# A change to a kernel

A Trainium2 kernel in Tile for eight cores. Each change is traced through the code before it is run; then its result is given, and at the end why.

## The inputs

From the reference program:

~~~python
D_MODEL = 1024
BATCH = 1
SEQ = 256
DEPTH = 2
GRID_W = 64
CTX_LEN = 256
D_MIX = D_MODEL
N_HEADS_MLA = 8
QK_NOPE_DIM = 64
QK_ROPE_DIM = 32
QK_HEAD_DIM = QK_NOPE_DIM + QK_ROPE_DIM
V_HEAD_DIM = 64
Q_LORA_RANK = 384
KV_LORA_RANK = 256
D_ATTN = N_HEADS_MLA * V_HEAD_DIM
D_CONV = D_MIX // 4
CONV_WIDTH = 31
D_POOL = D_MIX // 4
POOL_WINDOWS = (2, 4, 8, 16)
POOL_GROUP_DIM = D_POOL // len(POOL_WINDOWS)
ROPE_THETA = 10000.0
Q_BLOCK = 128
OFF_Q = 0
OFF_KV = OFF_Q + Q_LORA_RANK
OFF_KR = OFF_KV + KV_LORA_RANK
OFF_CONV = OFF_KR + QK_ROPE_DIM
OFF_POOL = OFF_CONV + 2 * D_CONV
D_IN = OFF_POOL + D_POOL
N_GROUPS = 4
EXPERTS_PER_GROUP = 8
N_EXPERTS = N_GROUPS * EXPERTS_PER_GROUP
TOP_K_IN_GROUP = 2
D_EXPERT = D_MODEL // 4
LN_EPS = 1e-5
RMS_EPS = 1e-6
DEEPNORM_ALPHA = (2 * DEPTH) ** 0.25
DEEPNORM_BETA = (8 * DEPTH) ** -0.25
kernel_name = "hymba_mla_conformer_pool_hmoe_diffusion_trunk"
~~~

The reference program's inputs, by name, type and shape, before any split over the cores:

~~~text
x: bfloat16 [1, 256, 1024]
c: bfloat16 [1, 1024]
ctx: bfloat16 [1, 256, 1024]
c_ctx: bfloat16 [1024]
w_ada: bfloat16 [2, 1024, 6144]
b_ada: bfloat16 [2, 6144]
w_in: bfloat16 [2, 1024, 1440]
g_q: bfloat16 [2, 384]
w_uq: bfloat16 [2, 384, 768]
g_kv: bfloat16 [2, 256]
w_ukv: bfloat16 [2, 256, 1024]
conv_w: bfloat16 [2, 31, 256]
conv_b: bfloat16 [2, 256]
conv_ln_g: bfloat16 [2, 256]
conv_ln_b: bfloat16 [2, 256]
pool_w: bfloat16 [2, 4, 64, 64]
pool_scale: bfloat16 [2, 256]
w_out: bfloat16 [2, 1024, 1024]
ln1_g: bfloat16 [2, 1024]
ln1_b: bfloat16 [2, 1024]
w_router_group: bfloat16 [2, 1024, 4]
b_router_group: bfloat16 [2, 4]
w_router_expert: bfloat16 [2, 1024, 32]
b_router_expert: bfloat16 [2, 32]
w_gate: bfloat16 [2, 32, 1024, 256]
w_up: bfloat16 [2, 32, 1024, 256]
w_down: bfloat16 [2, 32, 256, 1024]
ln2_g: bfloat16 [2, 1024]
ln2_b: bfloat16 [2, 1024]
~~~

## The kernel

This version passes the check below. Parts that the changes do not touch are left out, as marked.

~~~python
import numpy as np
import ml_dtypes
from concourse import mybir, bass
F32 = mybir.dt.float32
BF = mybir.dt.bfloat16
ACT = mybir.ActivationFunctionType
ALU = mybir.AluOpType
AX = mybir.AxisListType
RG = [list(range(8))]
ALPHA = float(4 ** 0.25)
SCALE = float(1.0 / np.sqrt(96.0))
WINDOWS = (2, 4, 8, 16)
def input_shard_spec():
    ex = (None, ("core_a", "core_b", "hbm"), None, None)
    return {"w_gate": ex, "w_up": ex, "w_down": ex}
def _consts():
    cf = np.zeros((8, 128, 320), np.float32)
    cb = np.zeros((128, 272), np.float32)
    cs = np.zeros((32, 544), np.float32)
    ca = np.zeros((8, 64, 2048), np.float32)
    eye = np.eye(128, dtype=np.float32)
    p = np.arange(128)
    pair = (p[:, None] % 64 == p[None, :] % 64) * 0.5
    inv_freq = np.power(10000.0, -np.arange(0, 16, 2, dtype=np.float32) / 16).astype(np.float32)
    for r in range(8):
        cf[r, :, 0:128] = pair
        inv = np.zeros((128, 2, 64), np.float32)
        A = np.zeros((2, 32, 4, 8, 2, 32), np.float32)
        pos = 32 * r + np.arange(32)
        for g, w in enumerate(WINDOWS):
# ... lines 31 to 33 left out
            inv[64 * (g % 2):64 * (g % 2) + 64, g // 2, :] = np.tile(1.0 / cnt, 2)[None, :]
            t = np.arange(256)
            M = ((t[:, None] >= lo[None]) & (t[:, None] <= hi[None])).astype(np.float32)
# ... lines 37 to 41 left out
        row, col = pos // 64, pos % 64
        def ang(q):
            a = q.astype(np.float32)[:, None] * inv_freq[None]
            return np.concatenate([a, a], -1)
        an = np.concatenate([ang(row), ang(col)], -1)
        cos, sin = np.cos(an), np.sin(an)
        sgn = np.tile(np.concatenate([-np.ones(8), np.ones(8)]), 2)
# ... lines 49 to 54 left out
    for R in range(8):
# ... lines 56 to 61 left out
def kernel(tc, ins, outs):
# ... lines 63 to 68 left out
    pid = nc.partition_id()
    V, S, G, T = nc.vector, nc.scalar, nc.gpsimd, nc.tensor
    SYNC = mybir.DependencyInfo(mybir.DependencyClass.Sync, mybir.DependencyReason.DATA)
    from contextlib import ExitStack
    with ExitStack() as st:
        sb = st.enter_context(tc.sbuf_pool(name="sb", bufs=1))
        wmoe = st.enter_context(tc.sbuf_pool(name="wmoe", bufs=3))
        wdp = st.enter_context(tc.sbuf_pool(name="wdp", bufs=4))
# ... lines 77 to 79 left out
        def bank(dt=F32):
            return pp.tile([128, 512], F32, tag="bank", name="bank") if dt == F32 else pp.tile([128, 1024], BF, tag="bank", name="bankb")
        def exchange(dst, src, **pat):
            with tc.collective(replica_groups=RG, shared_outs=[dst], sems=1) as cc:
                (recv,) = cc.sems
                inc = cc.remote_dma_broadcast_einops(dst, src, remote_sem=recv, **pat)
                cc.wait_inc(recv, inc, acquire=[dst])
        gate = [None]
        def load(out, in_):
            i = nc.sync.dma_start(out=out, in_=in_)
            if gate[0] is not None:
                tc.add_manual_dep(i.ins, gate[0].ins.name, SYNC, reason="gate")
            return i
        crow = sb.tile([16, 128], BF, name="crow")
        load(crow[0:8, :], ins["c"].rearrange("o (k p) -> (o k) p", p=128))
        load(crow[8:16, :], ins["c_ctx"].rearrange("(k p) -> k p", p=128))
        cb = sb.tile([128, 272], BF, name="cb")
        load(cb[:], cbd[:, :])
        identb = cb[:, 0:128]
        triD = cb[:, 128:256]
        iotab = cb[:, 256:272]
        wada = [None, None]
        def load_ada(l, part):
            n, off = (256, 0) if part == 0 else (512, 2048)
            if part == 0:
                wada[l] = sb.tile([128, 8 * 768], BF, name=f"wada{l}", tag="dg")
            w = wada[l][:, 2048 * part:2048 * part + 8 * n].rearrange("p (k n) -> p k n", k=8)
            for h in range(part + 1):
                kk = slice(0, 8) if part == 0 else slice(4 * h, 4 * h + 4)
                load(w[:, kk, :], ins["w_ada"][l, :, bass.ds(pid * n + off, n)].rearrange("(k p) n -> p k n", p=128)[:, kk, :])
            b = sb.tile([1, n], BF, name=f"bada{part}{l}", tag=f"bada{part}")
            load(b[:], ins["b_ada"][l:l + 1, bass.ds(pid * n + off, n)])
            return w, b
        adaw = {}
        adaw[0, 0] = load_ada(0, 0)
        xh = sb.tile([128, 512], BF, name="xh", tag="xh")
        for h in range(2):
            for ty, nm in enumerate(("x", "ctx")):
                load(xh[64 * h + 32 * ty:64 * h + 32 * ty + 32, :],
                     ins[nm][0, bass.ds(pid * 32, 32), 512 * h:512 * h + 512])
        cs = sb.tile([32, 544], BF, name="cs")
        load(cs[:], csd[:, :])
        selT = cs[:, 0:512].rearrange("p (r t) -> p r t", r=8)
        s42 = cs[:, 512:528].rearrange("p (r t) -> p r t", r=8)
        ones4 = cs[0:1, 528:532]
        def load_win(l):
            w_in = sb.tile([128, 8, 1440], BF, name="w_in")
            src = ins["w_in"][l].rearrange("(k p) n -> p k n", p=128)
            for i in range(4):
                load(w_in[:, 2 * i:2 * i + 2, :], src[:, 2 * i:2 * i + 2, :])
            return w_in
        L = [{}, {}]
        L[0]["w_in"] = load_win(0)
        cf = sb.tile([128, 320], F32, name="cf")
        load(cf[:], cfd[bass.ds(pid, 1), :, :].rearrange("o p n -> (o p) n"))
        pairf = cf[:, 0:128]
        invc = cf[:, 128:256].rearrange("p (c t) -> p c t", c=2)
        cosT = cf[0:64, 256:288]
        sinT = cf[0:64, 288:320]
        identf_t = sb.tile([128, 128], F32, name="identf")
        V.tensor_copy(identf_t[:], identb)
        identf = identf_t[:]
        def load_small(l):
            d = L[l]
            def bc(nm, lo, np_, n, tile_):
                load(tile_[lo:lo + np_, 0:n], ins[nm][l:l + 1, 0:n].broadcast_to([np_, n]))
            gkv = sb.tile([128, 256], BF, name="gkv")
            bc("g_kv", 64, 64, 256, gkv)
            gq = sb.tile([64, 384], BF, name="gq")
            bc("g_q", 0, 64, 384, gq)
            w_uq = sb.tile([128, 3, 768], BF, name="w_uq")
            load(w_uq[:], ins["w_uq"][l].rearrange("(k p) n -> p k n", p=128))
            w_ukv = sb.tile([128, 2, 1024], BF, name="w_ukv")
            load(w_ukv[:], ins["w_ukv"][l].rearrange("(k p) n -> p k n", p=128))
            cw = sb.tile([33, 256], BF, name="cw")
            load(cw[0:31, :], ins["conv_w"][l])
            load(cw[31:32, :], ins["pool_scale"][l:l + 1, :])
            cvp = sb.tile([64, 3, 256], BF, name="cvp")
            for i, nm in enumerate(("conv_b", "conv_ln_g", "conv_ln_b")):
                load(cvp[:, i, :], ins[nm][l:l + 1, :].broadcast_to([64, 256]))
            pw = sb.tile([128, 2, 128], BF, name="pw")
            G.memset(pw[:], 0.0)
            for g in range(4):
                a = 64 * (g % 2)
                load(pw[a:a + 64, g // 2, a:a + 64], ins["pool_w"][l, g])
            d.update(w_uq=w_uq, w_ukv=w_ukv, gq=gq, gkv=gkv, cvp=cvp, cw=cw, pw=pw)
        def load_layer_b(l):
            d = L[l]
            w_out = sb.tile([128, 8, 1024], BF, name="w_out", tag="dg")
            src = ins["w_out"][l].rearrange("(k p) n -> p k n", p=128)
            for i in range(2):
                load(w_out[:, 4 * i:4 * i + 4, :], src[:, 4 * i:4 * i + 4, :])
            lnp = sb.tile([128, 4, 512], BF, name="lnp")
            for i, nm in enumerate(("ln1_g", "ln1_b", "ln2_g", "ln2_b")):
                for h in range(2):
                    load(lnp[64 * h:64 * h + 64, i, :],
                         ins[nm][l:l + 1, 512 * h:512 * h + 512].broadcast_to([64, 512]))
            wr = sb.tile([128, 8, 36], BF, name="wr")
            load(wr[:, :, 0:4], ins["w_router_group"][l].rearrange("(k p) n -> p k n", p=128))
            load(wr[:, :, 4:36], ins["w_router_expert"][l].rearrange("(k p) n -> p k n", p=128))
            rb = sb.tile([128, 36], BF, name="rb")
            load(rb[:, 0:4], ins["b_router_group"][l:l + 1, :].broadcast_to([128, 4]))
            load(rb[:, 4:36], ins["b_router_expert"][l:l + 1, :].broadcast_to([128, 32]))
            d.update(w_out=w_out, lnp=lnp, wr=wr, rb=rb)
        def load_experts(l):
            r = []
            for e in range(4):
                wgt = wmoe.tile([128, 8, 256], BF, name="wgt")
                load(wgt[:], ins["w_gate"][l, e].rearrange("(k p) n -> p k n", p=128))
                wup = wmoe.tile([128, 8, 256], BF, name="wup")
                load(wup[:], ins["w_up"][l, e].rearrange("(k p) n -> p k n", p=128))
                wdn = wdp.tile([128, 2, 1024], BF, name="wdn")
                load(wdn[:], ins["w_down"][l, e].rearrange("(k p) n -> p k n", p=128))
                r.append((wgt, wup, wdn))
            return r
        mhalf = sb.tile([128, 1], F32, name="mhalf")
        G.memset(mhalf[:], -0.5)
        def rstd_of(var, p0, p1, scale, eps, nm):
            v = wk.tile([128, 1], F32, name=nm + "v")
            V.tensor_scalar(v[p0:p1], var, float(scale), float(eps), op0=ALU.mult, op1=ALU.add)
            r = wk.tile([128, 1], F32, name=nm + "r")
            G.tensor_tensor(r[p0:p1], v[p0:p1], mhalf[p0:p1], op=ALU.pow)
            return r
        psc = bank(BF)
        T.transpose(psc[:, 0:16], crow[:], identb[0:16, 0:16])
        cT = sb.tile([128, 16], F32, name="cT")
        V.tensor_copy(cT[:], psc[:, 0:16])
        th = sb.tile([128, 16], F32, name="th")
        S.activation(th[:], cT[:], ACT.Tanh, scale=0.5)
        sl = sb.tile([128, 16], F32, name="sl")
        V.scalar_tensor_tensor(sl[:], th[:], 1.0, cT[:], op0=ALU.add, op1=ALU.mult)
        V.tensor_scalar(sl[:], sl[:], 0.5, None, op0=ALU.mult)
        sT = sb.tile([128, 8, 4], BF, name="sT")
        slv = sl[:].rearrange("p (v k) -> p k v", v=2)
        V.tensor_copy(sT[:, :, 0:2], slv)
        V.tensor_tensor(sT[:, :, 2:4], slv, sT[:, :, 0:2], op=ALU.subtract)
        adaA = [sb.tile([32, 2, 256], BF, name=f"adaA{l}", tag=f"adaA{l}") for l in range(2)]
        adaB = [sb.tile([32, 2, 512], BF, name=f"adaB{l}") for l in range(2)]
        def ada_part(l, part):
            w, b = adaw[l, part]
            n = 256 if part == 0 else 512
            src = sb.tile([4, 2, n], BF, name=f"asrc{part}{l}", tag=f"asrc{part}")
            ps = bank()
            for k in range(8):
                T.matmul(ps[0:4, 0:n], lhsT=sT[:, k, :], rhs=w[:, k, :], start=(k == 0), stop=False)
            T.matmul(ps[0:4, 0:n], lhsT=ones4, rhs=b[:], start=False, stop=True)
            S.activation(src[:, 0, :], ps[0:4, 0:n], ACT.Copy)
            V.tensor_tensor(src[:, 1, :], ps[0:4, 0:n], src[:, 0, :], op=ALU.subtract)
            exchange((adaA if part == 0 else adaB)[l][:], src[:], repeat="R p a f -> S (R p) a f")
        def mod1_feat(l):
            ps = bank()
            for v in range(2):
                for k in range(8):
                    for hl in range(2):
                        o = v * 16 + k * 2
                        T.matmul(ps[:, o:o + 2], lhsT=adaA[l][:, hl, (k % 2) * 128:(k % 2) * 128 + 128],
                                 rhs=s42[:, 4 * v + k // 2, :], start=(hl == 0), stop=(hl == 1))
            m = sb.tile([128, 2, 16], F32, name=f"mod1{l}")
            V.tensor_copy(m[:, 0, :], ps[:, 0:16])
            V.tensor_scalar(m[:, 1, :], ps[:, 16:32], 1.0, None, op0=ALU.add)
            return m
        def mod_bc(l):
            res = []
            for j in range(4):
                ps = bank()
                for h in range(2):
                    for hl in range(2):
                        T.matmul(ps[64 * h:64 * h + 64, :], lhsT=selT[:, 2 * j + h, :], rhs=adaB[l][:, hl, :],
                                 start=(hl == 0), stop=(hl == 1))
                t = sb.tile([128, 512], F32, name=f"modbc{j}")
                S.activation(t[:], ps[:], ACT.Identity, bias=(1.0 if j == 2 else 0.0))
                res.append(t)
            return res
        def prep_q(l):
            d = L[l]
            wukT = sb.tile([128, 4, 256], BF, name="wukT")
            wkc = sb.tile([128, 2, 512], BF, name="wkc", tag="Pb")
            for c in range(2):
                V.tensor_copy(wkc[:, c, :].rearrange("p (h n) -> p h n", h=8),
                              d["w_ukv"][:, c, :].rearrange("p (h n) -> p h n", h=8)[:, :, 0:64])
            psw = bank(BF)
            for pr in range(4):
                for c in range(2):
                    src = wkc[:, c, 128 * pr:128 * pr + 128]
                    T.transpose(psw[:, pr * 256 + c * 128:pr * 256 + c * 128 + 128], src, identb)
            S.activation(wukT[:].rearrange("p a b -> p (a b)"), psw[:], ACT.Copy)
            d["wukT"] = wukT
        def prep_conv(l):
            d = L[l]
            psd = bank(BF)
            for c in range(2):
                T.transpose(psd[:, c * 32:c * 32 + 32], d["cw"][0:32, c * 128:c * 128 + 128], identb[0:32, 0:32])
            cwT = sb.tile([128, 2, 32], F32, name="cwT")
            V.tensor_scalar(cwT[:, :, 0:31], psd[:, 0:64].rearrange("p (c n) -> p c n", c=2)[:, :, 0:31], 0.5, None, op0=ALU.mult)
            V.tensor_copy(cwT[:, :, 31:32], psd[:, 0:64].rearrange("p (c n) -> p c n", c=2)[:, :, 31:32])
            d["cwT"] = cwT
            diag = sb.tile([128, 2, 31, 128], BF, name="diag", tag="dg")
            for c in range(2):
                for t in range(31):
                    if t % 3 == 2:
                        S.activation(diag[:, c, t, :], identb, ACT.Copy, scale=cwT[:, c, t:t + 1])
                    else:
                        V.tensor_scalar(diag[:, c, t, :], identb, cwT[:, c, t:t + 1], None, op0=ALU.mult)
            d["diag"] = diag
        ada_part(0, 0)
        xf = sb.tile([128, 512], F32, name="xf0", tag="xx")
        S.activation(xf[:], xh[:], ACT.Copy)
        mod1 = [mod1_feat(0), None]
        UTg = sb.tile([128, 10, 256], BF, name="UTg")
        G.memset(UTg[:, 0, :], 0.0)
        G.memset(UTg[:, 9, :], 0.0)
        ktsrc = sb.tile([128, 5, 64], BF, name="ktsrc")
        G.memset(ktsrc[:, 4, :], 0.0)
        def split_ps(hi, lo, ps):
            S.activation(hi, ps, ACT.Copy)
            V.tensor_tensor(lo, ps, hi, op=ALU.subtract)
        def post_norm(xin, psy, gate, lng, lnb, nm):
            y = wk.tile([128, 512], F32, name="pn_y")
            V.tensor_tensor(y[:], psy[:], gate[:], op=ALU.mult)
            z = y
            V.scalar_tensor_tensor(z[:], xin[:], ALPHA, y[:], op0=ALU.mult, op1=ALU.add)
            stt = wk.tile([128, 6], F32, name="pn_st")
            V.bn_stats(stt[:], z[:])
            mv = wk.tile([128, 2], F32, name="pn_mv")
            V.bn_aggr(mv[:], stt[:])
            V.scalar_tensor_tensor(mv[:, 1:2], mv[:, 0:1], mv[:, 0:1], mv[:, 1:2], op0=ALU.mult, op1=ALU.add)
            ps = bank()
            T.matmul(ps[:, 0:2], lhsT=pairf, rhs=mv[:], start=True, stop=True)
            mm = wk.tile([128, 2], F32, name="pn_mm")
            V.tensor_copy(mm[:], ps[:, 0:2])
            nv = wk.tile([128, 1], F32, name="pn_nv")
# ... lines 311 to 314 left out
            o = sb.tile([128, 512], F32, name=nm, tag="xx" if nm == "x2" else nm)
            V.scalar_tensor_tensor(o[:], t[:], r[:], lnb, op0=ALU.mult, op1=ALU.add)
            return o
        def layer(l, xf, mod):
# ... lines 319 to 325 left out
            hT = sb.tile([128, 8, 2, 64], BF, name="hT", tag="hT")
            hf = wk.tile([128, 512], F32, name="hf", tag="hf")
# ... lines 328 to 332 left out
            S.activation(hT[:, :, 0, :], hfv, ACT.Copy)
            V.tensor_tensor(hT[:, :, 1, :], hfv, hT[:, :, 0, :], op=ALU.subtract)
            w = d["w_in"]
            psA, psB = bank(), bank()
            for k in range(8):
                for hl in range(2):
                    s0 = dict(start=(k == 0 and hl == 0), stop=(k == 7 and hl == 1))
                    lt = hT[:, k, hl, :]
                    ra = w[:, k, 384:960].rearrange("p (a n) -> p a n", a=2)[:, :, 0:256]
# ... lines 342 to 346 left out
            for k in range(8):
                for hl in range(2):
                    k_last = T.matmul(psK[0:64, 0:32], lhsT=hT[:, k, hl, :], rhs=w[:, k, 640:672],
                             start=(k == 0 and hl == 0), stop=(k == 7 and hl == 1))
            if not last:
                gate[0] = k_last
                load_small(0)
                adaw[0, 1] = load_ada(0, 1)
                gate[0] = None
                prep_q(0)
            ckv = psA[64:128, 0:256]
            junk = wk.tile([128, 384], F32, name="junk")
            ssk = wk.tile([128, 1], F32, name="ssk")
            S.activation(junk[64:128, 0:256], ckv, ACT.Square, accum_out=ssk[64:128])
            rk = rstd_of(ssk[64:128], 64, 128, 1.0 / 256, 1e-6, "rk")
            cn = wk.tile([128, 256], F32, name="cn")
            V.scalar_tensor_tensor(cn[64:128], ckv, rk[64:128], d["gkv"][64:128, :], op0=ALU.mult, op1=ALU.mult)
            vsrc = sb.tile([128, 512], BF, name="vsrc")
            S.activation(vsrc[64:128, 0:256], cn[64:128], ACT.Copy)
            V.tensor_tensor(vsrc[64:128, 256:512], cn[64:128], vsrc[64:128, 0:256], op=ALU.subtract)
            psk = bank()
            for c in range(2):
# ... lines 369 to 372 left out
            def rope(src3, nh, nm):
                o = wk.tile([64, nh, 32], F32, name=nm + "o")
                V.tensor_tensor(o[:], src3, cosT.unsqueeze(1).broadcast_to([64, nh, 32]), op=ALU.mult)
                r = wk.tile([64, nh, 32], F32, name=nm + "r")
# ... lines 377 to 386 left out
            kr3 = wk.tile([64, 96], BF, name="kr3")
# ... lines 388 to 393 left out
            KTg = sb.tile([128, 8, 5, 64], BF, name="KTg", tag="KD")
            exchange(KTg[:], ktsrc[:], repeat="R p a f -> S p R a f")
            Vg = sb.tile([128, 8, 512], BF, name="Vg", tag="VH")
# ... lines 397 to 399 left out
            tg = wk.tile([128, 256], F32, name="tg")
            S.activation(tg[64:128], psB[64:128, 0:256], ACT.Tanh, scale=0.5)
            u2 = wk.tile([128, 256], F32, name="u2")
# ... lines 403 to 406 left out
            utsrc = sb.tile([128, 2, 2, 64], BF, name="utsrc")
            split_ps(utsrc[:, :, 0, :], utsrc[:, :, 1, :], psu[:, 0:128].rearrange("p (c t) -> p c t", c=2))
            exchange(UTg[:, 1:9, :], utsrc[:].rearrange("p a b t -> p (a b t)"), repeat="R p f -> S p R f")
            pisrc = sb.tile([64, 512], BF, name="pisrc")
            split_ps(pisrc[:, 0:256], pisrc[:, 256:512], psB[0:64, 0:256])
            PIg = sb.tile([64, 8, 512], BF, name="PIg", tag="PY")
            exchange(PIg[:], pisrc[:], repeat="R p f -> S p R f")
            ssq = wk.tile([128, 1], F32, name="ssq")
            S.activation(junk[0:64, 0:384], psA[0:64, 0:384], ACT.Square, accum_out=ssq[0:64])
            rq = rstd_of(ssq[0:64], 0, 64, 1.0 / 384, 1e-6, "rq")
            qn = wk.tile([64, 384], F32, name="qn")
            V.scalar_tensor_tensor(qn[:], psA[0:64, 0:384], rq[0:64], d["gq"][:], op0=ALU.mult, op1=ALU.mult)
# ... lines 419 to 421 left out
            qnT = sb.tile([128, 3, 2, 64], BF, name="qnT")
# ... lines 423 to 432 left out
            qnp = sb.tile([128, 2, 4, 64], BF, name="qnp")
# ... lines 434 to 436 left out
            for k in range(3):
                for hl in range(2):
                    rr = wq[:, k, :].rearrange("p (h n) -> p h n", h=8)[:, :, 64:96]
                    T.matmul(psr2[0:64, 0:256], lhsT=qnT[:, k, hl, :], rhs=rr,
                             start=(k == 0 and hl == 0), stop=(k == 2 and hl == 1))
            qr = rope(psr2[0:64, 0:256].rearrange("p (n i) -> p n i", n=8), 8, "qr")
            pst = bank()
            for h in range(8):
                T.transpose(pst[0:32, 64 * h:64 * h + 64], qr[:, h, :], identf[0:64, 0:64])
            qrs = sb.tile([96, 2, 2, 4, 32], BF, name="qrs")
            for ty in range(2):
                pv = pst[0:32, :].rearrange("p (r b t q) -> p t b r q", r=4, b=2, t=2)[:, ty]
                S.activation(qrs[0:32, ty], pv, ACT.Copy)
                V.tensor_tensor(qrs[32:64, ty], pv, qrs[0:32, ty], op=ALU.subtract)
                S.activation(qrs[64:96, ty], pv, ACT.Copy)
            qa = []
            qas = sb.tile([128, 2, 2, 2, 2, 4, 32], BF, name="qas", tag="PT")
            for b in range(2):
                ps = bank()
# ... lines 456 to 463 left out
                for ty in range(2):
                    S.activation(t[:, 0, :, ty], pv[:, :, ty], ACT.Copy)
                    q_last = V.tensor_tensor(t[:, 1, :, ty], pv[:, :, ty], t[:, 0, :, ty], op=ALU.subtract)
                qa.append(t)
            if not last:
                prep_conv(0)
                mod[:] = mod_late(0)
                poolA = sb.tile([64, 4, 8, 64], BF, name="poolA")
                load(poolA[:], cad[bass.ds(pid, 1), :, :].rearrange("o p (g s t) -> (o p) g s t", g=4, s=8))
                L[0]["poolA"] = L[1]["poolA"] = poolA
            gate[0] = q_last
            load_layer_b(l)
            experts = load_experts(l)
            gate[0] = None
            mixT = sb.tile([128, 8, 2, 64], BF, name="mixT")
            uw = sb.tile([128, 4, 62, 2], BF, name="uw")
            for (off, a, b_, lo) in ((0, 17, 32, 0), (1, 0, 32, 15), (2, 0, 15, 47)):
                src = UTg[:, bass.ds(pid + off, 1), :].rearrange("p o (a t q) -> p (o a) q t", q=32, t=2)
                V.tensor_copy(uw[:, :, lo:lo + b_ - a, :], src[:, :, a:b_, :])
            psc = bank()
            for c in range(2):
                for t in range(31):
                    for hl in range(2):
                        T.matmul(psc[64 * hl:64 * hl + 64, 128 * c:128 * c + 128],
                                 lhsT=uw[:, 2 * c + hl, t:t + 32, :].rearrange("p q t -> p (q t)"),
                                 rhs=d["diag"][:, c, t, :], start=(t == 0), stop=(t == 30))
            cl = wk.tile([64, 256], F32, name="cl")
            V.tensor_tensor(cl[:], psc[64:128, 0:256], d["cvp"][:, 0, :], op=ALU.add)
            V.tensor_tensor(cl[:], psc[0:64, 0:256], cl[:], op=ALU.add)
            cst = wk.tile([64, 6], F32, name="cst")
            V.bn_stats(cst[:], cl[:])
            cmv = wk.tile([64, 2], F32, name="cmv")
            V.bn_aggr(cmv[:], cst[:])
            rc = rstd_of(cmv[:, 1:2], 0, 64, 1.0, 1e-5, "rc")
            V.scalar_tensor_tensor(cl[:], cl[:], cmv[:, 0:1], d["cvp"][:, 1, :], op0=ALU.subtract, op1=ALU.mult)
            V.scalar_tensor_tensor(cl[:], cl[:], rc[0:64], d["cvp"][:, 2, :], op0=ALU.mult, op1=ALU.add)
            ct = wk.tile([64, 256], F32, name="ct")
            S.activation(ct[:], cl[:], ACT.Tanh, scale=0.5)
            V.scalar_tensor_tensor(ct[:], ct[:], 1.0, cl[:], op0=ALU.add, op1=ALU.mult)
            V.tensor_scalar(ct[:], ct[:], 0.5, None, op0=ALU.mult)
            pscT = bank()
            for c in range(2):
                T.transpose(pscT[:, 64 * c:64 * c + 64], ct[:, 128 * c:128 * c + 128], identf[0:64, 0:64])
            split_ps(mixT[:, 4:6, 0, :].rearrange("p c (t q) -> p c t q", t=2), mixT[:, 4:6, 1, :].rearrange("p c (t q) -> p c t q", t=2), pscT[:, 0:128].rearrange("p (c q t) -> p c t q", c=2, t=2))
            psm = bank()
            for g in range(4):
                i = 0
                for s in range(8):
                    for hl in range(2):
                        a = 64 * (g % 2)
                        T.matmul(psm[a:a + 64, 64 * (g // 2):64 * (g // 2) + 64],
                                 lhsT=PIg[:, s, hl * 256 + g * 64:hl * 256 + g * 64 + 64], rhs=d["poolA"][:, g, s, :],
                                 start=(i == 0), stop=(i == 15))
                        i += 1
            pm = wk.tile([128, 2, 64], F32, name="pm")
            V.tensor_tensor(pm[:], psm[:, 0:128].rearrange("p (c t) -> p c t", c=2), invc, op=ALU.mult)
            pmh = wk.tile([128, 2, 2, 64], BF, name="pmh")
            S.activation(pmh[:, 0], pm[:], ACT.Copy)
            V.tensor_tensor(pmh[:, 1], pm[:], pmh[:, 0], op=ALU.subtract)
            psl = bank()
            for c in range(2):
                for hl in range(2):
                    T.matmul(psl[:, 64 * c:64 * c + 64], lhsT=d["pw"][:, c, :], rhs=pmh[:, hl, c, :],
                             start=(hl == 0), stop=(hl == 1))
            pl = wk.tile([128, 2, 64], F32, name="pl")
            for c in range(2):
                V.tensor_scalar(pl[:, c, :], psl[:, 64 * c:64 * c + 64], d["cwT"][:, c, 31:32], None, op0=ALU.mult)
            S.activation(mixT[:, 6:8, 0, :], pl[:], ACT.Copy)
            V.tensor_tensor(mixT[:, 6:8, 1, :], pl[:], mixT[:, 6:8, 0, :], op=ALU.subtract)
            Pb = sb.tile([128, 4, 512], BF, name="Pb", tag="Pb")
            G.memset(Pb[:, 2:4, :], 0.0)
            packs = [(0, 0), (0, 1)] if last else [(0, 0), (0, 1), (1, 0), (1, 1)]
            for (ty, b) in packs:
                pk = ty * 2 + b
                n = 512 if ty == 0 else 256
                ps = bank()
                i = 0
                for c in range(2):
                    for (qh, kh) in ((0, 0), (1, 0), (0, 1)):
                        rhs = KTg[:, :, c * 2 + kh, :] if ty == 0 else KTg[:, :, c * 2 + kh, 32:64]
                        T.matmul(ps[:, 0:n], lhsT=qa[b][:, qh, c, ty].rearrange("p r q -> p (r q)"), rhs=rhs,
                                 start=(i == 0), stop=False)
                        i += 1
                rhs = KTg[0:96, :, 4, :] if ty == 0 else KTg[0:96, :, 4, 32:64]
                T.matmul(ps[:, 0:n], lhsT=qrs[:, ty, b].rearrange("p r q -> p (r q)"), rhs=rhs, start=False, stop=True)
                mx = wk2.tile([128, 1], F32, name="mx")
                V.reduce_max(mx[:], ps[:, 0:n], axis=AX.X)
                nm = wk2.tile([128, 1], F32, name="nmx")
                V.tensor_scalar(nm[:], mx[:], -SCALE, None, op0=ALU.mult)
                den = wk2.tile([128, 1], F32, name="den")
                pe = wk2.tile([128, 512], BF, name="pexp")
                S.activation(pe[:, 0:n], ps[:, 0:n], ACT.Exp, scale=SCALE, bias=nm[:], accum_out=den[:])
                rden = wk2.tile([128, 1], F32, name="rden")
# ... lines 557 to 563 left out
            PT = sb.tile([128, 4, 4, 128], BF, name="PT", tag="PT")
# ... lines 565 to 574 left out
            for c in range(2):
# ... lines 576 to 581 left out
                t = sb.tile([128, 2, 4, 4, 32], BF, name=f"oT{c}", tag=f"oT{c}")
# ... lines 583 to 615 left out
            h2 = wk.tile([128, 512], F32, name="h2", tag="hf")
# ... lines 617 to 622 left out
            h2T = sb.tile([128, 2, 8, 64], BF, name="h2T", tag="hT")
            split_ps(h2T[:, 0].rearrange("p k t -> p (k t)"), h2T[:, 1].rearrange("p k t -> p (k t)"), psh[:])
            hb = sb.tile([128, 512], BF, name="hb")
# ... lines 626 to 632 left out
            lg = wk.tile([128, 36], F32, name="lg")
            V.tensor_tensor(lg[:], psg[:, 0:36], d["rb"][:], op=ALU.add)
            gm = wk.tile([128, 2], F32, name="gm")
            V.reduce_max(gm[:, 0:1], lg[:, 0:4], axis=AX.X)
            goh = wk.tile([128, 4], F32, name="goh")
            V.tensor_scalar(goh[:], lg[:, 0:4], gm[:, 0:1], -1e30, op0=ALU.is_lt, op1=ALU.mult)
            em = wk.tile([128, 4, 8], F32, name="em")
# ... lines 640 to 642 left out
            t8 = wk.tile([128, 8], F32, name="t8")
            V.max(t8[:], emf)
            selb = wk.tile([128, 32], BF, name="selb")
# ... lines 646 to 652 left out
            rkm = wk.tile([128, 32], F32, name="rkm")
            V.tensor_tensor(rkm[:], psr[:, 0:32], selb[:], op=ALU.mult)
            cmx = wk.tile([1, 2], F32, name="cmx")
            def make_sel(j):
                rk = rkm
                if j:
                    rk = wk.tile([128, 32], F32, name="rkj")
                    V.tensor_scalar(rk[:], rkm[:], -16.0 * j, None, op0=ALU.add)
                Sel = sb.tile([128, 2, 8, 2, 16], BF, name="Sel")
                for g in range(2):
                    V.tensor_tensor(Sel[:, g], rk[:].rearrange("p (r e) -> p r e", r=8)[:, :, 2 * g:2 * g + 2].unsqueeze(3).broadcast_to([128, 8, 2, 16]),
                                    iotab.unsqueeze(1).unsqueeze(1).broadcast_to([128, 8, 2, 16]), op=ALU.is_equal)
                return Sel
            def dispatch(Sel):
                srcs = sb.tile([128, 2, 8, 8, 32], BF, name="srcs", tag="VH")
                Hcs = sb.tile([128, 2, 8, 8, 32], BF, name="Hcs", tag="KD")
# ... lines 669 to 691 left out
            def combine_weights():
                gs = wk.tile([128, 2], F32, name="gs")
                gex = wk.tile([128, 4], F32, name="gex")
                V.tensor_scalar(gm[:, 1:2], gm[:, 0:1], -1.0, None, op0=ALU.mult)
                S.activation(gex[:], lg[:, 0:4], ACT.Exp, bias=gm[:, 1:2], accum_out=gs[:, 0:1])
                nv1 = wk.tile([128, 1], F32, name="nv1")
                V.tensor_scalar(nv1[:], t8[:, 0:1], -1.0, None, op0=ALU.mult)
                t2 = wk.tile([128, 2], F32, name="t2")
                S.activation(t2[:], t8[:, 0:2], ACT.Exp, bias=nv1[:], accum_out=gs[:, 1:2])
                ex = wk.tile([128, 32], F32, name="ex")
                S.activation(ex[:], emf, ACT.Exp, bias=nv1[:])
                dn = wk.tile([128, 1], F32, name="dn")
                V.tensor_tensor(dn[:], gs[:, 0:1], gs[:, 1:2], op=ALU.mult)
                V.reciprocal(dn[:], dn[:])
                cmb = wk.tile([128, 32], F32, name="cmb")
                V.tensor_tensor(cmb[:], ex[:], selb[:], op=ALU.mult)
                cmbb = wk.tile([128, 32], BF, name="cmbb")
                V.tensor_scalar(cmbb[:], cmb[:], dn[:], 0.5, op0=ALU.mult, op1=ALU.mult)
                return cmbb
            def sel_weighted(Sel, cmbb):
                SelW = sb.tile([64, 4, 8, 16], BF, name="SelW")
                for g in range(2):
                    V.tensor_tensor(SelW[:, 2 * g:2 * g + 2].rearrange("p e r s -> p r e s"), Sel[0:64, g],
                                    cmbb[0:64, :].rearrange("p (r e) -> p r e", r=8)[:, :, 2 * g:2 * g + 2].unsqueeze(3).broadcast_to([64, 8, 2, 16]),
                                    op=ALU.mult)
                psT = bank(BF)
                for e in range(4):
                    T.transpose(psT[:, 64 * e:64 * e + 64], SelW[:, e].rearrange("p r s -> p (r s)"), identb[0:64, 0:64])
                SelWT = sb.tile([128, 4, 64], BF, name="SelWT")
                S.activation(SelWT[:].rearrange("p e t -> p (e t)"), psT[:, 0:256], ACT.Copy)
                return SelWT
            def run_experts(experts, Hc):
                Yd = []
                ys = sb.tile([128, 2, 2, 1024], BF, name="ys", tag="PY")
                yds = sb.tile([128, 2, 2, 1024], BF, name="yds", tag="VH")
                for g in range(2):
                    y = ys[:, g]
                    hids = []
                    for ee in range(2):
                        wgt, wup, wdn = experts[2 * g + ee]
                        ps = bank()
                        for a, w in enumerate((wgt, wup)):
                            for m in range(2):
                                o = 256 * a + 128 * m
                                for k in range(8):
                                    T.matmul(ps[:, o:o + 128], lhsT=w[:, k, 128 * m:128 * m + 128],
                                             rhs=Hc[g][:, :, k, 16 * ee:16 * ee + 16], start=(k == 0), stop=(k == 7))
                        t = wk2.tile([128, 256], F32, name="mt")
                        S.activation(t[:], ps[:, 0:256], ACT.Tanh, scale=0.5)
                        V.scalar_tensor_tensor(t[:], t[:], 1.0, ps[:, 0:256], op0=ALU.add, op1=ALU.mult)
                        hid = wk2.tile([128, 2, 128], BF, name="hid")
                        V.tensor_tensor(hid[:].rearrange("p m t -> p (m t)"), t[:], ps[:, 256:512], op=ALU.mult)
                        hids.append(hid)
                    for ee in range(2):
                        wdn = experts[2 * g + ee][2]
                        for h in range(2):
                            ps = bank()
                            for m in range(2):
                                T.matmul(ps[:], lhsT=hids[ee][:, m, :], rhs=wdn[:, m, 512 * h:512 * h + 512],
                                         start=(m == 0), stop=(m == 1))
                            if h:
                                V.tensor_copy(y[:, ee, 512:1024], ps[:])
                            else:
                                S.activation(y[:, ee, 0:512], ps[:], ACT.Copy)
                    yd = yds[:, g]
                    exchange(yd.rearrange("p e f -> p (e f)"), y.rearrange("p e f -> p (e f)"),
                             rearrange="R (S p) f -> S (R p) f")
                    Yd.append(yd)
                return Yd
            def gather(SelWT, Yd):
                ps = bank()
                for e in range(4):
                    for h in range(2):
                        T.matmul(ps[64 * h:64 * h + 64, :], lhsT=SelWT[:, e, :], rhs=Yd[e // 2][:, e % 2, 512 * h:512 * h + 512],
                                 start=(e == 0), stop=(e == 3))
                return ps
            Sel = make_sel(0)
            Hc = dispatch(Sel)
            V.reduce_max(cmx[:, 0:1], psr[0:1, 32:64], axis=AX.X)
            V.tensor_copy(cmx[:, 1:2], cmx[:, 0:1])
            call = sb.tile([1, 8, 2], F32, name="call")
            exchange(call[:], cmx[:], repeat="R p f -> S p R f")
            vmx = wk.tile([1, 1], F32, name="vmx")
            V.reduce_max(vmx[:], call[:].rearrange("p a b -> p (a b)"), axis=AX.X)
            vmi = wk.tile([1, 1], mybir.dt.int32, name="vmi")
            V.tensor_copy(vmi[:], vmx[:])
            cmbb = combine_weights()
            SelWT = sel_weighted(Sel, cmbb)
            if not last:
                L[1]["w_in"] = load_win(1)
                load_small(1)
                mod1[1] = mod1_feat(1)
                prep_q(1)
                prep_conv(1)
            Yd = run_experts(experts, Hc)
            psy = gather(SelWT, Yd)
            most = nc.values_load(vmi[0:1, 0:1], min_val=0, max_val=64)
            with tc.If(most > 16):
                for j in range(1, 4):
                    Sel = make_sel(j)
                    Hc = dispatch(Sel)
                    SelWT = sel_weighted(Sel, cmbb)
                    Yd = run_experts(load_experts(l), Hc)
                    ps = gather(SelWT, Yd)
                    add = wk.tile([128, 512], F32, name="addy", tag="pn_y")
                    V.tensor_copy(add[:], ps[:])
                    V.tensor_tensor(psy[:], psy[:], add[:], op=ALU.add)
            return post_norm(x1, psy, mod[3], d["lnp"][:, 2, :], d["lnp"][:, 3, :], "x2")
        def mod_late(l):
            ada_part(l, 1)
            return mod_bc(l)
        mod = [None] * 4
        latmask = sb.tile([128, 1], F32, name="latmask")
# ... lines 805 to 809 left out
        mod = mod_bc(1)
        x3 = layer(1, x2, mod)
        fin = sb.tile([128, 512], BF, name="fin", tag="xh")
        V.tensor_copy(fin[:], x3[:])
        for h in range(2):
            fg = sb.tile([32, 8, 512], BF, name=f"fg{h}", tag=["VH", "PY"][h])
# ... lines 816 to 818 left out
~~~

## The check

Each version is built for the chip and then run in the instruction-level simulator with its race detector on. The run must end, and the outputs must be finite and agree with the reference within bounds. A version can fail by a data race, a semaphore race, a deadlock, NaN or inf, wrong values, a read of memory that it has not written, or a refusal by the build. The simulator fills memory that was never written with NaN and refuses most reads of bytes that still belong to an earlier tile. Tile gives a tile its slot at its first write; tiles of one tag take their slots in the order in which the code first writes them, while other ready work may be reordered; a deadlock over slots is found when the kernel is built. The race detector takes semaphore waits and drains, with what follows from them, as order. Queue order serves between TensorE's matmuls and transposes, except in the row-tile case below; on another engine it does not order a compute instruction's write after an earlier compute instruction's read, whatever the distance. It also counts as data races, when nothing orders them, two engines on one PSUM bank and 32-partition quadrant, reads included; two matmuls from different row tiles of one tiling mode into one bank and quadrant; and two Pool instructions in which different Q7 cores both read or both write the same 16 partitions, the cores being counted from each operand's start partition. A wait on an engine's compute instruction covers its earlier compute instructions. Most reads of SBUF or PSUM bytes last written under another tensor's name are refused, padding included.

## Change 1, to the kernel above

~~~diff
--- before.py
+++ after.py
@@ -98,18 +98,22 @@
         identb = cb[:, 0:128]
         triD = cb[:, 128:256]
         iotab = cb[:, 256:272]
-        wada = [None, None]
         def load_ada(l, part):
             n, off = (256, 0) if part == 0 else (512, 2048)
-            if part == 0:
-                wada[l] = sb.tile([128, 8 * 768], BF, name=f"wada{l}", tag="dg")
-            w = wada[l][:, 2048 * part:2048 * part + 8 * n].rearrange("p (k n) -> p k n", k=8)
+            w = sb.tile([128, 8, n], BF, name=f"wada{part}{l}", tag="Pb" if part == 0 else "PY")
             for h in range(part + 1):
                 kk = slice(0, 8) if part == 0 else slice(4 * h, 4 * h + 4)
                 load(w[:, kk, :], ins["w_ada"][l, :, bass.ds(pid * n + off, n)].rearrange("(k p) n -> p k n", p=128)[:, kk, :])
             b = sb.tile([1, n], BF, name=f"bada{part}{l}", tag=f"bada{part}")
             load(b[:], ins["b_ada"][l:l + 1, bass.ds(pid * n + off, n)])
             return w, b
+        pre = {}
+        def load_cw(l):
+            cw = sb.tile([33, 256], BF, name="cw")
+            load(cw[0:31, :], ins["conv_w"][l])
+            load(cw[31:32, :], ins["pool_scale"][l:l + 1, :])
+            L[l]["cw"] = cw
+        L = [{}, {}]
         adaw = {}
         adaw[0, 0] = load_ada(0, 0)
         xh = sb.tile([128, 512], BF, name="xh", tag="xh")
@@ -122,13 +126,68 @@
         selT = cs[:, 0:512].rearrange("p (r t) -> p r t", r=8)
         s42 = cs[:, 512:528].rearrange("p (r t) -> p r t", r=8)
         ones4 = cs[0:1, 528:532]
+        psc = bank(BF)
+        T.transpose(psc[:, 0:16], crow[:], identb[0:16, 0:16])
+        cT = sb.tile([128, 16], F32, name="cT")
+        V.tensor_copy(cT[:], psc[:, 0:16])
+        th = sb.tile([128, 16], F32, name="th")
+        S.activation(th[:], cT[:], ACT.Tanh, scale=0.5)
+        sl = sb.tile([128, 16], F32, name="sl")
+        V.scalar_tensor_tensor(sl[:], th[:], 1.0, cT[:], op0=ALU.add, op1=ALU.mult)
+        V.tensor_scalar(sl[:], sl[:], 0.5, None, op0=ALU.mult)
+        sT = sb.tile([128, 8, 4], BF, name="sT")
+        slv = sl[:].rearrange("p (v k) -> p k v", v=2)
+        V.tensor_copy(sT[:, :, 0:2], slv)
+        V.tensor_tensor(sT[:, :, 2:4], slv, sT[:, :, 0:2], op=ALU.subtract)
+        asrc_done = [None]
+        adaA = [sb.tile([32, 2, 256], BF, name=f"adaA{l}", tag=f"adaA{l}") for l in range(2)]
+        adaB = [sb.tile([32, 2, 512], BF, name=f"adaB{l}") for l in range(2)]
+        def ada_part(l, part):
+            w, b = adaw[l, part]
+            n = 256 if part == 0 else 512
+            src = sb.tile([4, 2, n], BF, name=f"asrc{part}{l}", tag=f"asrc{part}")
+            ps = bank()
+            for k in range(8):
+                T.matmul(ps[0:4, 0:n], lhsT=sT[:, k, :], rhs=w[:, k, :], start=(k == 0), stop=False)
+            T.matmul(ps[0:4, 0:n], lhsT=ones4, rhs=b[:], start=False, stop=True)
+            S.activation(src[:, 0, :], ps[0:4, 0:n], ACT.Copy)
+            asrc_done[0] = V.tensor_tensor(src[:, 1, :], ps[0:4, 0:n], src[:, 0, :], op=ALU.subtract)
+            exchange((adaA if part == 0 else adaB)[l][:], src[:], repeat="R p a f -> S (R p) a f")
+        def mod1_feat(l):
+            ps = bank()
+            for v in range(2):
+                for k in range(8):
+                    for hl in range(2):
+                        o = v * 16 + k * 2
+                        T.matmul(ps[:, o:o + 2], lhsT=adaA[l][:, hl, (k % 2) * 128:(k % 2) * 128 + 128],
+                                 rhs=s42[:, 4 * v + k // 2, :], start=(hl == 0), stop=(hl == 1))
+            m = sb.tile([128, 2, 16], F32, name=f"mod1{l}")
+            V.tensor_copy(m[:, 0, :], ps[:, 0:16])
+            V.tensor_scalar(m[:, 1, :], ps[:, 16:32], 1.0, None, op0=ALU.add)
+            return m
+        def mod_bc(l):
+            res = []
+            for j in range(4):
+                ps = bank()
+                for h in range(2):
+                    for hl in range(2):
+                        T.matmul(ps[64 * h:64 * h + 64, :], lhsT=selT[:, 2 * j + h, :], rhs=adaB[l][:, hl, :],
+                                 start=(hl == 0), stop=(hl == 1))
+                t = sb.tile([128, 512], F32, name=f"modbc{j}")
+                S.activation(t[:], ps[:], ACT.Identity, bias=(1.0 if j == 2 else 0.0))
+                res.append(t)
+            return res
         def load_win(l):
             w_in = sb.tile([128, 8, 1440], BF, name="w_in")
             src = ins["w_in"][l].rearrange("(k p) n -> p k n", p=128)
-            for i in range(4):
-                load(w_in[:, 2 * i:2 * i + 2, :], src[:, 2 * i:2 * i + 2, :])
+            w_parts = lambda a, b: [load(w_in[:, 2 * i:2 * i + 2, :], src[:, 2 * i:2 * i + 2, :]) for i in range(a, b)]
+            w_parts(0, 2)
+            if l == 0:
+                ada_part(0, 0)
+                gate[0] = asrc_done[0]
+            w_parts(2, 4)
             return w_in
-        L = [{}, {}]
+        load_cw(0)
         L[0]["w_in"] = load_win(0)
         cf = sb.tile([128, 320], F32, name="cf")
         load(cf[:], cfd[bass.ds(pid, 1), :, :].rearrange("o p n -> (o p) n"))
@@ -151,9 +210,6 @@
             load(w_uq[:], ins["w_uq"][l].rearrange("(k p) n -> p k n", p=128))
             w_ukv = sb.tile([128, 2, 1024], BF, name="w_ukv")
             load(w_ukv[:], ins["w_ukv"][l].rearrange("(k p) n -> p k n", p=128))
-            cw = sb.tile([33, 256], BF, name="cw")
-            load(cw[0:31, :], ins["conv_w"][l])
-            load(cw[31:32, :], ins["pool_scale"][l:l + 1, :])
             cvp = sb.tile([64, 3, 256], BF, name="cvp")
             for i, nm in enumerate(("conv_b", "conv_ln_g", "conv_ln_b")):
                 load(cvp[:, i, :], ins[nm][l:l + 1, :].broadcast_to([64, 256]))
@@ -162,7 +218,7 @@
             for g in range(4):
                 a = 64 * (g % 2)
                 load(pw[a:a + 64, g // 2, a:a + 64], ins["pool_w"][l, g])
-            d.update(w_uq=w_uq, w_ukv=w_ukv, gq=gq, gkv=gkv, cvp=cvp, cw=cw, pw=pw)
+            d.update(w_uq=w_uq, w_ukv=w_ukv, gq=gq, gkv=gkv, cvp=cvp, pw=pw)
         def load_layer_b(l):
             d = L[l]
             w_out = sb.tile([128, 8, 1024], BF, name="w_out", tag="dg")
@@ -200,56 +256,10 @@
             r = wk.tile([128, 1], F32, name=nm + "r")
             G.tensor_tensor(r[p0:p1], v[p0:p1], mhalf[p0:p1], op=ALU.pow)
             return r
-        psc = bank(BF)
-        T.transpose(psc[:, 0:16], crow[:], identb[0:16, 0:16])
-        cT = sb.tile([128, 16], F32, name="cT")
-        V.tensor_copy(cT[:], psc[:, 0:16])
-        th = sb.tile([128, 16], F32, name="th")
-        S.activation(th[:], cT[:], ACT.Tanh, scale=0.5)
-        sl = sb.tile([128, 16], F32, name="sl")
-        V.scalar_tensor_tensor(sl[:], th[:], 1.0, cT[:], op0=ALU.add, op1=ALU.mult)
-        V.tensor_scalar(sl[:], sl[:], 0.5, None, op0=ALU.mult)
-        sT = sb.tile([128, 8, 4], BF, name="sT")
-        slv = sl[:].rearrange("p (v k) -> p k v", v=2)
-        V.tensor_copy(sT[:, :, 0:2], slv)
-        V.tensor_tensor(sT[:, :, 2:4], slv, sT[:, :, 0:2], op=ALU.subtract)
-        adaA = [sb.tile([32, 2, 256], BF, name=f"adaA{l}", tag=f"adaA{l}") for l in range(2)]
-        adaB = [sb.tile([32, 2, 512], BF, name=f"adaB{l}") for l in range(2)]
-        def ada_part(l, part):
-            w, b = adaw[l, part]
-            n = 256 if part == 0 else 512
-            src = sb.tile([4, 2, n], BF, name=f"asrc{part}{l}", tag=f"asrc{part}")
+        def warm(n):
             ps = bank()
-            for k in range(8):
-                T.matmul(ps[0:4, 0:n], lhsT=sT[:, k, :], rhs=w[:, k, :], start=(k == 0), stop=False)
-            T.matmul(ps[0:4, 0:n], lhsT=ones4, rhs=b[:], start=False, stop=True)
-            S.activation(src[:, 0, :], ps[0:4, 0:n], ACT.Copy)
-            V.tensor_tensor(src[:, 1, :], ps[0:4, 0:n], src[:, 0, :], op=ALU.subtract)
-            exchange((adaA if part == 0 else adaB)[l][:], src[:], repeat="R p a f -> S (R p) a f")
-        def mod1_feat(l):
-            ps = bank()
-            for v in range(2):
-                for k in range(8):
-                    for hl in range(2):
-                        o = v * 16 + k * 2
-                        T.matmul(ps[:, o:o + 2], lhsT=adaA[l][:, hl, (k % 2) * 128:(k % 2) * 128 + 128],
-                                 rhs=s42[:, 4 * v + k // 2, :], start=(hl == 0), stop=(hl == 1))
-            m = sb.tile([128, 2, 16], F32, name=f"mod1{l}")
-            V.tensor_copy(m[:, 0, :], ps[:, 0:16])
-            V.tensor_scalar(m[:, 1, :], ps[:, 16:32], 1.0, None, op0=ALU.add)
-            return m
-        def mod_bc(l):
-            res = []
-            for j in range(4):
-                ps = bank()
-                for h in range(2):
-                    for hl in range(2):
-                        T.matmul(ps[64 * h:64 * h + 64, :], lhsT=selT[:, 2 * j + h, :], rhs=adaB[l][:, hl, :],
-                                 start=(hl == 0), stop=(hl == 1))
-                t = sb.tile([128, 512], F32, name=f"modbc{j}")
-                S.activation(t[:], ps[:], ACT.Identity, bias=(1.0 if j == 2 else 0.0))
-                res.append(t)
-            return res
+            for i in range(n):
+                T.matmul(ps[:, 0:256], lhsT=identb, rhs=cb[:, 0:256], start=True, stop=True)
         def prep_q(l):
             d = L[l]
             wukT = sb.tile([128, 4, 256], BF, name="wukT")
@@ -281,9 +291,13 @@
                     else:
                         V.tensor_scalar(diag[:, c, t, :], identb, cwT[:, c, t:t + 1], None, op0=ALU.mult)
             d["diag"] = diag
-        ada_part(0, 0)
+        load_small(0)
+        adaw[0, 1] = load_ada(0, 1)
+        gate[0] = None
         xf = sb.tile([128, 512], F32, name="xf0", tag="xx")
         S.activation(xf[:], xh[:], ACT.Copy)
+        prep_conv(0)
+        warm(28)
         mod1 = [mod1_feat(0), None]
         UTg = sb.tile([128, 10, 256], BF, name="UTg")
         G.memset(UTg[:, 0, :], 0.0)
@@ -348,12 +362,6 @@
                 for hl in range(2):
                     k_last = T.matmul(psK[0:64, 0:32], lhsT=hT[:, k, hl, :], rhs=w[:, k, 640:672],
                              start=(k == 0 and hl == 0), stop=(k == 7 and hl == 1))
-            if not last:
-                gate[0] = k_last
-                load_small(0)
-                adaw[0, 1] = load_ada(0, 1)
-                gate[0] = None
-                prep_q(0)
             ckv = psA[64:128, 0:256]
             junk = wk.tile([128, 384], F32, name="junk")
             ssk = wk.tile([128, 1], F32, name="ssk")
@@ -449,6 +457,7 @@
                 S.activation(qrs[0:32, ty], pv, ACT.Copy)
                 V.tensor_tensor(qrs[32:64, ty], pv, qrs[0:32, ty], op=ALU.subtract)
                 S.activation(qrs[64:96, ty], pv, ACT.Copy)
+            prep_q(l)
             qa = []
             qas = sb.tile([128, 2, 2, 2, 2, 4, 32], BF, name="qas", tag="PT")
             for b in range(2):
@@ -466,15 +475,9 @@
                     q_last = V.tensor_tensor(t[:, 1, :, ty], pv[:, :, ty], t[:, 0, :, ty], op=ALU.subtract)
                 qa.append(t)
             if not last:
-                prep_conv(0)
-                mod[:] = mod_late(0)
                 poolA = sb.tile([64, 4, 8, 64], BF, name="poolA")
                 load(poolA[:], cad[bass.ds(pid, 1), :, :].rearrange("o p (g s t) -> (o p) g s t", g=4, s=8))
                 L[0]["poolA"] = L[1]["poolA"] = poolA
-            gate[0] = q_last
-            load_layer_b(l)
-            experts = load_experts(l)
-            gate[0] = None
             mixT = sb.tile([128, 8, 2, 64], BF, name="mixT")
             uw = sb.tile([128, 4, 62, 2], BF, name="uw")
             for (off, a, b_, lo) in ((0, 17, 32, 0), (1, 0, 32, 15), (2, 0, 15, 47)):
@@ -516,7 +519,7 @@
                                  start=(i == 0), stop=(i == 15))
                         i += 1
             pm = wk.tile([128, 2, 64], F32, name="pm")
-            V.tensor_tensor(pm[:], psm[:, 0:128].rearrange("p (c t) -> p c t", c=2), invc, op=ALU.mult)
+            e1_last = V.tensor_tensor(pm[:], psm[:, 0:128].rearrange("p (c t) -> p c t", c=2), invc, op=ALU.mult)
             pmh = wk.tile([128, 2, 2, 64], BF, name="pmh")
             S.activation(pmh[:, 0], pm[:], ACT.Copy)
             V.tensor_tensor(pmh[:, 1], pm[:], pmh[:, 0], op=ALU.subtract)
@@ -530,6 +533,12 @@
                 V.tensor_scalar(pl[:, c, :], psl[:, 64 * c:64 * c + 64], d["cwT"][:, c, 31:32], None, op0=ALU.mult)
             S.activation(mixT[:, 6:8, 0, :], pl[:], ACT.Copy)
             V.tensor_tensor(mixT[:, 6:8, 1, :], pl[:], mixT[:, 6:8, 0, :], op=ALU.subtract)
+            gate[0] = e1_last
+            load_layer_b(l)
+            experts = load_experts(l)
+            gate[0] = None
+            if not last:
+                mod[:] = mod_late(0)
             Pb = sb.tile([128, 4, 512], BF, name="Pb", tag="Pb")
             G.memset(Pb[:, 2:4, :], 0.0)
             packs = [(0, 0), (0, 1)] if last else [(0, 0), (0, 1), (1, 0), (1, 1)]
@@ -779,9 +788,9 @@
             SelWT = sel_weighted(Sel, cmbb)
             if not last:
                 L[1]["w_in"] = load_win(1)
+                load_cw(1)
                 load_small(1)
                 mod1[1] = mod1_feat(1)
-                prep_q(1)
                 prep_conv(1)
             Yd = run_experts(experts, Hc)
             psy = gather(SelWT, Yd)
~~~

### Trace

**Step 1. Hunks in order.**
- `wada` is removed. `load_ada` now makes `w` `[128, 8, n]` with tag `"Pb"` for part 0 and `"PY"` for part 1, where both parts were in one `"dg"` tile. `load_cw` is new, and `L` moves up.
- The SiLU, `ada_part`, `mod1_feat` and `mod_bc` blocks move above `load_win`. `load_win(0)` calls `ada_part(0, 0)` midway and sets `gate[0] = asrc_done[0]`.
- `cw` leaves `load_small`.
- The old copies of those blocks go. `warm(n)` is new: one bank, n matmuls.
- `load_small(0)`, `load_ada(0, 1)`, `prep_conv(0)` and `warm(28)` now stand before layer 0.
- In the layer, the gated loads and `prep_q(0)` after `k_last` go. `prep_q(l)` is placed after `qrs`.
- `prep_conv(0)`, `mod_late(0)`, `load_layer_b` and `load_experts` leave their place after `qa`. The loads come after the pool branch gated on `e1_last`, with `mod[:] = mod_late(0)` behind them.
- `load_cw(1)` is added and `prep_q(1)` removed in the MoE part.

**Step 2. Sizes of the retagged tiles.** Part 0 is 8 × 256 × 2 = 4096 bytes per partition. `Pb` is 4 × 512 × 2 = 4096. Part 1 is 8 × 512 × 2 = 8192, and `PIg` is 8 × 512 × 2 = 8192. `dg` was at least 16384 for `w_out` (8 × 1024 × 2) already. No tag grows, so no space question arises.

**Step 3. Names and the early `ada_part(0, 0)`.** Is everything defined when `load_win(0)` calls it? `adaw[0, 0]` is set just after `L`; `sT`, `ones4`, `adaA`, `exchange` and `bank` are all above. `crow`, `cb` and `cs` have been loaded. The gate is the last V instruction on `asrc00`, whose inputs are loads issued ungated before it. The gated loads (`w_in` parts 2 and 3, `cf`, `load_small(0)`, `load_ada(0, 1)`) feed none of its inputs. `gate[0] = None` ends the span. No cycle arises here.

**Step 4. `cw`.** `prep_conv(0)` reads `d["cw"][0:32]`. `load_cw(0)` writes rows 0 to 30 and row 31 under that name and sets `L[l]["cw"]`. For layer 1, `load_cw(1)` precedes `prep_conv(1)`; the single `cw` slot is free after the layer 0 transposes. Closed.

**Step 5. `warm(28)`.** The operands are `identb` `[128, 128]` and `cb[:, 0:256]`, bf16, and the output is `[128, 256]` fp32, 1024 bytes in one bank. Every matmul has `start=True, stop=True`, all on TensorE with full rows, so queue order serves. Nobody reads the tile. It is legal.

**Step 6. Tag `"Pb"`.** The order of first writes is `wada00`, then `wkc` (layer 0), then `Pb`, then `wkc` (layer 1), then `Pb`, as far as printed. `wada00` is last read by `ada_part(0, 0)`, before layer 0. `wkc` is read by the transposes into `psw` inside `prep_q`, before `G.memset(Pb[:, 2:4, :], 0.0)`. Each earlier tile's readers stand ahead of the next tile. Where layer 1's `load_ada` calls fall is not printed, so they are set aside.

**Step 7. Tag `"dg"`.** `diag` is written in `prep_conv(0)`, read by the 31-tap convolution, and `w_out` follows behind `e1_last`. The readers come first, so this closes.

**Step 8. Tag `"PY"`, layer 0.** The pool is `sb`, `bufs=1`, so there is one slot. The first writes in code order, as far as printed, are:
- `wada10`, by `adaw[0, 1] = load_ada(0, 1)` before the layer;
- `PIg`, by `exchange(PIg[:], pisrc[:], ...)` in the layer;
- later, `ys`.

The only reader of `wada10` is `T.matmul(ps[0:4, 0:n], lhsT=sT[:, k, :], rhs=w[:, k, :], ...)` in `ada_part(0, 1)`, called from `mod_late(0)`. That call is now after the pool branch, so it stands after both the write of `PIg` and the reads of it. Can the scheduler pull those matmuls ahead of `PIg`'s write, as other ready work may be reordered?

**Step 9. What `ada_part(0, 1)` needs.** `sT`, `w`, `b` and `ones4` are all ready early; none depends on `PIg`. It also needs `ps = bank()`, a tile with tag `"bank"`. Tiles of one tag are first written in code order, and every `bank()` call, fp32 or bf16, uses that tag.

Between the exchange of `PIg` and this `ps`, the code writes the banks of the query branch, `psw` in `prep_q(l)`, `psc`, `pscT`, `psm` and `psl`. The one that matters is `psm`: its first write is the g = 0, s = 0, hl = 0 matmul, with `lhsT=PIg[:, s, hl * 256 + g * 64:...]`, that is `PIg[:, 0, 0:64]`. It cannot run before `PIg` holds its data. The number of banks does not matter, since the order of first writes binds even with a free bank.

**Step 10. The cycle by hand.**
- `PIg`'s first write waits for the `"PY"` slot, held by `wada10`.
- `wada10` is released after the eight k-matmuls of `ada_part(0, 1)`.
- The k = 0 matmul is the first write of that call's `ps`, which must follow the first write of `psm`.
- The first write of `psm` reads `PIg`.

The chain returns to its start. `psl` lies on it too: its operand `pmh` comes from `psm`.

**Step 11. Was there such a link before?** Formerly part 1 lived in `"dg"`, followed by `diag`, with `prep_conv(0)` just before `mod_late(0)`. The only bank between was `psd`, whose first write reads `cw`, not `diag`. So `ada_part(0, 1)` could run ahead of `diag`. The new arrangement has a bank whose first writer reads the blocked tile, which is what the old one lacked.

**Step 12. Could `PIg` avoid the slot?** In layer 0 its tag is literally `tag="PY"`, and the pool has `bufs=1`. `load_ada(0, 1)` is called with part 1, so `"Pb" if part == 0 else "PY"` yields `"PY"`. Its DMAs are traced before the layer, so order within the tag gives `wada10` the slot first. No escape is seen.

**Step 13. Remaining places.** `prep_q(l)` after `qrs` needs `w_ukv`, loaded by then in both layers, and the printed read of `wukT` follows or lies in the left-out lines after it. `poolA` is loaded before `psm`. `e1_last` is itself downstream of `psm`, so the loads behind it would also never start.

**Step 14. Weighing.** The slot cycle through `"PY"` and the bank order holds on every schedule and would be met while the build allocates slots, before any simulated instruction. No space, operand or name fault was found that would precede it. The forecast is a deadlock over slots found by the build.

Verdict before the run: it deadlocks (chance of passing: 4 in 100).

### Result

The version deadlocked.

~~~text
concourse.bass_interp.DeadlockException: Deadlock detected!
Tile pw_1408 (needed by I-1409, InstMemset from kernel.py::217) is waiting for a slot of tag 'pw' (without tag= or offset=, a tile's tag is its name) of pool 'sb' (bufs=1); all of that tag's slots are held by pw_195.
Tile wada01_1177 (needed by I-1178, InstDMACopy from kernel.py::89) is waiting for a slot of tag 'Pb' of pool 'sb' (bufs=1); all of that tag's slots are held by Pb_986.
Tile w_ukv_1402 (needed by I-1403, InstDMACopy from kernel.py::89) is waiting for a slot of tag 'w_ukv' (without tag= or offset=, a tile's tag is its name) of pool 'sb' (bufs=1); all of that tag's slots are held by w_ukv_189.
Tile PIg_505 (needed by I-506, InstRemoteDMABroadcastHostgenTriggerAnt from kernel.py::83) is waiting for a slot of tag 'PY' of pool 'sb' (bufs=1); all of that tag's slots are held by wada10_201.
Tile mixT_2961 (needed by I-3347, InstMemset from kernel.py::609) is waiting for a slot of tag 'mixT' (without tag= or offset=, a tile's tag is its name) of pool 'sb' (bufs=1); all of that tag's slots are held by mixT_667.
If the tiles on a line above must be live at the same time, raise bufs= for their tag or give some of them another tag.
Core 0, ins I-508, InstRemoteDMABroadcastHostgenTriggerAnt from kernel.py::85 deadlocked waiting for instruction I-506, InstRemoteDMABroadcastHostgenTriggerAnt from kernel.py::83 to complete in instruction I-508
Core 0, ins I-509, InstRemoteWaitInc from kernel.py::86 deadlocked waiting for instruction I-508, InstRemoteDMABroadcastHostgenTriggerAnt from kernel.py::85 to complete in instruction I-509
Core 0, ins I-509, InstRemoteWaitInc from kernel.py::86 deadlocked waiting for instruction I-506, InstRemoteDMABroadcastHostgenTriggerAnt from kernel.py::83 to start in instruction I-509
Core 0, ins I-820, InstMatmult from kernel.py::517 deadlocked waiting for instruction I-509, InstRemoteWaitInc from kernel.py::86 to complete in instruction I-820
[cut]
~~~

## Trying a fix

Steps 8 to 10 found this fault: the message has PIg_505 waiting for the one "PY" slot, held by wada10_201, whose reader's bank in `mod_late(0)` follows `psm`. I-820, which waits for I-509, is likely `psm`'s first matmul. The other slot lines name later tiles.

~~~diff
--- before.py
+++ after.py
@@ -418,4 +418,6 @@
             pisrc = sb.tile([64, 512], BF, name="pisrc")
             split_ps(pisrc[:, 0:256], pisrc[:, 256:512], psB[0:64, 0:256])
+            if not last:
+                mod[:] = mod_late(0)
             PIg = sb.tile([64, 8, 512], BF, name="PIg", tag="PY")
             exchange(PIg[:], pisrc[:], repeat="R p f -> S p R f")
@@ -538,6 +540,4 @@
             experts = load_experts(l)
             gate[0] = None
-            if not last:
-                mod[:] = mod_late(0)
             Pb = sb.tile([128, 4, 512], BF, name="Pb", tag="Pb")
             G.memset(Pb[:, 2:4, :], 0.0)
~~~

All readers of `wada10` now precede `PIg`, and their banks precede `psm`, so nothing that frees "PY" needs `PIg`. The early loads stay. No tile is added; five banks are first written earlier, while `psA` is still live. The main risk is layer 1's "PY" tile: if `ada_part(1, 1)` stands behind `run_experts` in left-out lines, a like cycle through `ys` could show. Chance of passing: 74 in 100.

The patched version passed the check.

The pass confirms that tag `PY` no longer closes a cycle once `ada_part(0, 1)` stands ahead of `PIg`; the patched version was not run on a chip. It cures the fault. It gives up the late place of `mod_late(0)`: later banks now follow its five, four of which need the `adaB` exchange. The forecast's cycle through `ys`, a guess at left-out lines, did not show. The old place after `qa` is another, untested.

## Why change 1 failed

Tiles of one tag are first written in code order, a rule that the check states, and it holds across the whole `bank` tag even when a bank is free. Before the change nothing tied `PIg` to `ada_part(0, 1)`: part 1 lay in `wada` under `dg`, and the next `dg` tile, `diag`, was read by no bank's first write ahead of that call.

On a chip. The build stops while the instructions are being ordered, so no program exists and nothing reaches a chip.

The trace in hindsight. Step 10 decided it, resting on step 9's point about the order of first writes. The message confirms the slot link; the bank link is in the code but in no printed line of the cut message. Step 6 set aside where layer 1's `load_ada` calls fall; the message shows that part 0's tile comes after `Pb` of layer 0. That wait was a consequence, since the patched version keeps the tag and passes. No second fault showed.

To carry over. When a change moves a tile to another one-slot tag or moves its last reader later, check whether that reader's PSUM tile comes, in its own tag's order, after a bank whose first write needs the tile waiting for the slot.
